# A change to a kernel

A Trainium2 kernel in raw Bass. Each change is traced through the code before it is run; then its result is given, and at the end why.

## The inputs

From the reference program:

~~~python
D_MODEL = 2048
BATCH = 1
SEQ = 512
DEPTH = 1
N_MIXERS = 3
D_INNER = D_MODEL
DIFF_HEADS = 8
DIFF_QK_DIM = D_INNER // (2 * DIFF_HEADS)
DIFF_V_DIM = 2 * DIFF_QK_DIM
MOBA_HEADS = 16
MOBA_HEAD_DIM = D_INNER // MOBA_HEADS
MOBA_BLOCK = 256
MOBA_TOPK = 3
MOBA_Q_CHUNK = 32
FOX_HEADS = 16
FOX_HEAD_DIM = D_INNER // FOX_HEADS
FORGET_W_SCALE = 0.1
FORGET_B_MIN = 2.0
FORGET_B_MAX = 5.0
REL_BUCKETS = 32
REL_MAX_DIST = 128
REL_HEADS = 16
Q_BLOCK = 128
LN_EPS = 1e-5
RMS_EPS = 1e-5
NEG = -1e30
DN_ALPHA = (2.0 * DEPTH) ** 0.25
DN_BETA = (8.0 * DEPTH) ** -0.25
kernel_name = "hybrid_diff_moba_fox_deepnorm"
~~~

The reference program's inputs, by name, type and shape:

~~~text
x: float32 [1, 512, 2048]
rel_bias: float32 [32, 16]
w_in_0: float32 [2048, 8192]
lam_q1_0: float32 [128]
lam_k1_0: float32 [128]
lam_q2_0: float32 [128]
lam_k2_0: float32 [128]
subln_g_0: float32 [256]
w_out_0: float32 [2048, 2048]
ln_g_0: float32 [2048]
ln_b_0: float32 [2048]
w_in_1: float32 [2048, 8192]
w_out_1: float32 [2048, 2048]
ln_g_1: float32 [2048]
ln_b_1: float32 [2048]
w_in_2: float32 [2048, 8208]
b_f_2: float32 [16]
w_out_2: float32 [2048, 2048]
ln_g_2: float32 [2048]
ln_b_2: float32 [2048]
w_in_3: float32 [2048, 8192]
lam_q1_3: float32 [128]
lam_k1_3: float32 [128]
lam_q2_3: float32 [128]
lam_k2_3: float32 [128]
subln_g_3: float32 [256]
w_out_3: float32 [2048, 2048]
ln_g_3: float32 [2048]
ln_b_3: float32 [2048]
~~~

## The kernel

This version passes the check below. Parts that the changes do not touch are left out, as marked.

~~~python
from contextlib import ExitStack
import math
import concourse.bass as bass
import numpy as np
from concourse import mybir
ALU = mybir.AluOpType
ACT = mybir.ActivationFunctionType
F32 = mybir.dt.float32
F32R = mybir.dt.float32r
P = 128
SEQ = 512
D = 2048
PAIRS = 8
PW = D // PAIRS
HD = PW // 2
ST = SEQ // P
XK = 2
KT = D // P
X_UNITS = [slice(0, 1), slice(1, 2), *(slice(k, k + XK) for k in range(2, KT, XK))]
QK = 4
QUARTERS = 4 * 4
VZ = 2 * 4
VK = KT // (QUARTERS - VZ)
QE = QK * PW
FK = QK // 2
EARLY = 4
RING = 4
LEAD = RING - 1
B = 32
A_TILES = ST * (ST + 1) // 2
A_EARLY = A_TILES - ST
NC = 512
CHUNKS = D // NC
OK = QE // NC
OQ = KT // OK
BUCKETS = 32
BIAS_W = 640
WARM = 8
SCALE = float(HD) ** -0.5
LAM_INIT = 0.8 - 0.6 * math.exp(-0.3 * 0)
ALPHA = 2.0 ** 0.25
EPS = 1e-5
MASKED = -1e30
LOWEST = -3.0e38
def diff_layer(nc, x, rel_bias, lam_q1, lam_k1, lam_q2, lam_k2, subln_g, ln_g, ln_b, x_cols, w_in_tiles,
               w_out_tiles, out):
    with ExitStack() as ctx:
        def sb(name, shape, dt=F32):
            return ctx.enter_context(nc.sbuf_tensor(name, shape, dt))
        def sem(name):
            return ctx.enter_context(nc.semaphore(name))
        xg_split = sb("xg_split", [P, 2, KT, SEQ], F32R)
        big = sb("big", [P, D * ST])
        r_rows = big[:].rearrange("p (s d) -> p s d", s=ST)
        g = big[:].rearrange("p (k s) -> p k s", k=KT)
        x_raw = g
        w_raw = sb("w_raw", [P, RING, QE])
        w_split = sb("w_split", [P, RING, 2, QE], F32R)
        operands = sb("operands", [P, 8 * QE], F32R)
        qT = operands[:, 0:2 * QE].rearrange("p (l h s) -> p l h s", l=2, h=2)
        kT = operands[:, 2 * QE:4 * QE].rearrange("p (l h s) -> p l h s", l=2, h=2)
        v = operands[:, 4 * QE:6 * QE].rearrange("p (l t e) -> p l t e", l=2, t=ST)
        aT = operands[:, 6 * QE:8 * QE].rearrange("p (b l s) -> p b l s", b=2, l=2)
        w_late = operands[:].rearrange("p (q l e) -> p q l e", q=4, l=2)
        g_early = operands[:, 0:4 * QE].rearrange("p (l k s) -> p l k s", l=2, k=EARLY)
        scratch = sb("scratch", [P, 2 * D])
        logits = scratch[:, 0:1024].rearrange("p (h s) -> p h s", h=2)
        aT_late = scratch[:, 0:ST * P].rearrange("p (n c) -> p n c", n=ST)
        gT = scratch[:, 0:1024].rearrange("p (t e c) -> p t e c", t=ST, e=2)
        silu_z = scratch[:, 1024:2048].rearrange("p (t e) -> p t e", t=ST)
        a_rows = scratch[:, 2048:2048 + A_TILES * P].rearrange("p (n c) -> p n c", n=A_TILES)
        gated = scratch[:, 2048:3072].rearrange("p (t e) -> p t e", t=ST)
        sq_junk = scratch[:, 3072:3072 + PW]
        gated_tiles = scratch[:, 2048:3072].rearrange("p (t e c) -> p t e c", t=ST, e=2)
        aT_early = scratch[:, 3328:3328 + A_EARLY * P].rearrange("p (n c) -> p n c", n=A_EARLY)
        lam_vecs = scratch[:, 1024:1024 + 4 * HD].rearrange("p (i n) -> p i n", i=4)
        lam_prod = scratch[:, 1536:1536 + 2 * HD].rearrange("p (i n) -> p i n", i=2)
        bias_line = scratch[0:16, 2048:2048 + BIAS_W]
        ln_g_all, ln_b_all = scratch[:, 0:D], scratch[:, D:2 * D]
        bias = sb("bias", [P, 2, SEQ])
        x_res = sb("x_res", [P, ST, NC])
        z_rows = x_res[:, 0:2].rearrange("p a (b e) -> p (a b) e", e=PW)
        ones = sb("ones", [P, P])
        table = sb("table", [16, BUCKETS])
        lam_sum = sb("lam_sum", [P, 2])
        lam_exp = sb("lam_exp", [P, 2])
        lam_diff = sb("lam_diff", [P, 1])
        neg_lam = sb("neg_lam", [P, 1])
        sub_raw = sb("sub_raw", [P, 2])
        sub_g = sb("sub_g", [P, 2])
        minus_half = sb("minus_half", [P, 1])
        row_max = sb("row_max", [P, 2])
        neg_max = sb("neg_max", [P, 2])
        row_sum = sb("row_sum", [P, 2])
        inv_sum = sb("inv_sum", [P, ST, 2])
        mix = sb("mix", [P, 1])
        sq_sum = sb("sq_sum", [P, ST])
        mean_sq = sb("mean_sq", [P, ST])
        rms = sb("rms", [P, ST])
        o_scale = sb("o_scale", [P, ST])
        stats = sb("stats", [P, ST, CHUNKS, 6])
        mean_var = sb("mean_var", [P, ST, 2])
        var_eps = sb("var_eps", [P, ST])
        r_std = sb("r_std", [P, ST])
        shift = sb("shift", [P, ST])
        line_dram = nc.dram_tensor("bias_lines", (16, BIAS_W), F32, kind="Internal")
        bias_dram = nc.dram_tensor("bias_by_distance", (16, P, BIAS_W), F32, kind="Internal")
        proj = ctx.enter_context(nc.psum_tensor("proj", [P, 4, 512], F32))
        att = ctx.enter_context(nc.psum_tensor("att", [P, 4, 512], F32))
        scores_of_tile = (att[:, 2].rearrange("p (h l s) -> p h l s", h=2, l=2),
                          att[:, 3].rearrange("p (h s) -> p h s", h=2), att[:, 0:2], att[:, 2:4])
        av = att[:, 2:4].rearrange("p b (l e) -> p b l e", l=2)
        g_banks, b_banks = proj, att
        def bank_cols(banks, cols):
            return banks[:, cols.start // NC:cols.stop // NC].rearrange("p b n -> p (b n)")
        x_loaded = [sem(f"x_loaded{i}") for i in range(len(X_UNITS))]
        raw_loaded = [sem(f"raw_loaded{i}") for i in range(RING)]
        small_loaded = sem("small_loaded")
        sub_loaded = sem("sub_loaded")
        table_loaded = sem("table_loaded")
        line_stored = sem("line_stored")
        bias_spread = sem("bias_spread")
        bias_loaded = sem("bias_loaded")
        res_loaded = sem("res_loaded")
        ln_loaded = sem("ln_loaded")
        out_stored = sem("out_stored")
        ones_ready = sem("ones_ready")
        consts_ready = sem("consts_ready")
        bias_line_ready = sem("bias_line_ready")
        lam_step = sem("lam_step")
        sub_ready = sem("sub_ready")
        lam_sums = sem("lam_sums")
        lam_exped = sem("lam_exped")
        first_loaded = sem("first_loaded")
        third_loaded = sem("third_loaded")
        third_hi = sem("third_hi")
        third_ready = sem("third_ready")
        first_q_hi = sem("first_q_hi")
        first_k_hi = sem("first_k_hi")
        first_ready = sem("first_ready")
        xT_hi = sem("xT_hi")
        xT_ready = sem("xT_ready")
        w_hi = sem("w_hi")
        w_ready = sem("w_ready")
        quarter_done = sem("quarter_done")
        q_hi = sem("q_hi")
# ... lines 147 to 169 left out
        o_ready = sem("o_ready")
        sq_ready = sem("sq_ready")
# ... lines 172 to 192 left out
        TOTAL = PAIRS * QUARTERS
        def ring(n):
            return n % RING
        def chunk_part(p, j):
            if isinstance(p, int) and p == 0:
                return j % 2, j // 2
            return j // QK, j % QK
        def a_tiles(t):
            return slice(t * (t + 1) // 2, (t + 1) * (t + 2) // 2)
        def turned_a(t):
            return aT_late if t == ST - 1 else aT_early[:, a_tiles(t)]
        def x_unit_of(k):
            return next(i for i, tiles in enumerate(X_UNITS) if tiles.start <= k < tiles.stop)
        def first_view(k, c, part):
            n = (k % FK * 2 + c) * PW
            return w_split[:, k // FK, part, n:n + PW]
        def first_raw(c):
            return w_raw[:, 0, c * PW:(c + 1) * PW]
        SECOND = slice(2 * PW, QE)
        def split_view(n_static, part):
            return w_split[:, ring(n_static), part]
        def out_split_view(n, part):
            return w_late[:, n - LAST, part] if LAST <= n < LAST + RING else split_view(n, part)
        def out_splits(c, i):
            n = TOTAL + c * OQ + i + LEAD
            if n < LAST:
                return [n]
            return {LAST: [LAST, LAST + 1, LAST + 2], LAST + 1: [LAST + 3, LAST + 4],
                    LAST + 2: [LAST + 5, LAST + 6], LAST + 3: [LAST + 7]}.get(n, [])
        def load_res(eng, c):
            eng.dma_start(x_res[:], x[0, :, c * NC:(c + 1) * NC].rearrange("(s p) d -> p s d", p=P)
                          ).then_inc(res_loaded, 16)
        block = ctx.enter_context(nc.Block())
        @block.sync
        def _(sp):
            def load_x(i):
                tiles = X_UNITS[i]
                sp.dma_start(x_raw[:, tiles], x_cols[:, tiles]).then_inc(x_loaded[i], 16)
            def load_in(p, j):
                if not (isinstance(p, int) and p == 0 and j < RING):
                    sp.wait_ge(w_ready, p * QUARTERS + (j - RING + 1))
                if j < VZ:
                    c, part = chunk_part(p, j)
                    tile = p * QUARTERS + c * QK + part
                else:
                    tile = p * QUARTERS + j
                sp.dma_start(w_raw[:, ring(j)], w_in_tiles[bass.ds(tile * P, P), :]
                             ).then_inc(raw_loaded[ring(j)], 16)
            def load_out(c, i):
                n = TOTAL + c * OQ + i
                tile = c * OQ + i
                sp.wait_ge(w_ready, n - RING + 1)
                sp.dma_start(w_raw[:, ring(n)], w_out_tiles[tile * P:(tile + 1) * P, :]
                             ).then_inc(raw_loaded[ring(n)], 16)
            load_x(0)
            sp.dma_start(w_raw[:, 0, 0:2 * PW], w_in_tiles[0:P, 0:2 * PW]).then_inc(first_loaded, 16)
            load_x(1)
            sp.dma_start(w_raw[:, 0, SECOND], w_in_tiles[0:P, SECOND]).then_inc(raw_loaded[0], 16)
            load_x(2)
            sp.dma_start(w_raw[:, 1, 0:2 * PW], w_in_tiles[QK * P:(QK + 1) * P, 0:2 * PW]).then_inc(third_loaded, 16)
            sp.dma_start(w_raw[:, 1, SECOND], w_in_tiles[QK * P:(QK + 1) * P, SECOND]).then_inc(raw_loaded[1], 16)
            load_x(3)
# ... lines 255 to 286 left out
        def _(pool):
            nc.gpsimd.memset(minus_half[:], -0.5).then_inc(consts_ready, 1)
            def spread_bias(p):
                heads = slice(2 * p, 2 * p + 2)
                pool.dma_start(bias_dram.ap()[heads].rearrange("h q w -> q h w"),
                               line_dram.ap()[heads].unsqueeze(0).to_broadcast([P, 2, BIAS_W])).then_inc(bias_spread, 16)
# ... lines 293 to 302 left out
            pool.wait_ge(consts_ready, 1)
            for p in range(PAIRS):
                pool.wait_ge(bias_spread, 16 * (p + 1))
                if p:
                    pool.wait_ge(max_ready, 2 * ST * p)
                pool.dma_start(bias[:], bass.AP(bias_dram, 2 * p * P * BIAS_W + P - 1,
                                                [[BIAS_W - 1, P], [P * BIAS_W, 2], [1, SEQ]])).then_inc(bias_loaded, 16)
                if p + 1 < PAIRS:
                    spread_bias(p + 1)
                for t in range(ST):
                    n = ST * p + t + 1
                    pool.wait_ge(sq_ready, n)
                    nc.gpsimd.tensor_scalar(mean_sq[:, t:t + 1], sq_sum[:, t:t + 1], 1.0 / PW, EPS,
                                            ALU.mult, ALU.add).then_inc(mean_ready, 1)
                    pool.wait_ge(mean_ready, n)
                    nc.gpsimd.tensor_tensor(rms[:, t:t + 1], mean_sq[:, t:t + 1], minus_half[:],
                                            ALU.pow).then_inc(rms_ready, 1)
            for s in range(ST):
                pool.wait_ge(var_ready, s + 1)
                nc.gpsimd.tensor_tensor(r_std[:, s:s + 1], var_eps[:, s:s + 1], minus_half[:],
                                        ALU.pow).then_inc(r_std_ready, 1)
                for i, cols in enumerate(POOL_PIECES):
                    part = r_rows[:, s, cols]
                    pool.wait_ge(act_normed, len(POOL_PIECES) * s + i + 1)
                    nc.gpsimd.tensor_tensor(part, part, ln_g_all[:, cols], ALU.mult).then_inc(pool_scaled, 1)
                    pool.wait_ge(pool_scaled, len(POOL_PIECES) * s + i + 1)
                    nc.gpsimd.tensor_tensor(part, part, ln_b_all[:, cols], ALU.add).then_inc(pool_rows_ready, 1)
        @block.scalar
        def _(act):
            def split_hi_at(p, j):
                a = j + LEAD
                act.wait_ge(raw_loaded[ring(a)], p * (16 * QUARTERS // RING) + 16 * (a // RING + 1))
                if not (isinstance(p, int) and p == 0 and j == 0):
                    act.wait_ge(quarter_done, p * QUARTERS + j)
                nc.scalar.activation(split_view(a, 0), w_raw[:, ring(a)], ACT.Copy).then_inc(w_hi, 1)
            def xT_split(i):
                act.wait_ge(x_loaded[i], 16)
                nc.scalar.activation(xg_split[:, 0, X_UNITS[i]], x_raw[:, X_UNITS[i]], ACT.Copy).then_inc(xT_hi, 1)
            def q_chunk(p):
                act.wait_ge(quarter_done, 7 if isinstance(p, int) and p == 0 else p * QUARTERS + QK)
                nc.scalar.activation(qT[:, 0], proj[:, 0:2], ACT.Copy, scale=SCALE).then_inc(q_hi, 1)
            def k_chunk(p):
                act.wait_ge(quarter_done, p * QUARTERS + VZ)
                for e in range(2):
                    nc.scalar.activation(kT[:, 0, e], proj[:, 2 + e], ACT.Copy).then_inc(k_hi, 1)
            def vz_tiles(p):
                for s in range(ST):
                    if s < ST - 1:
                        act.wait_ge(vz_done, p * (ST - 1) + s + 1)
                    else:
                        act.wait_ge(quarter_done, (p + 1) * QUARTERS)
                    nc.scalar.activation(silu_z[:, s], proj[:, s, PW:2 * PW], ACT.Exp, scale=-1.0)
                    nc.scalar.activation(z_rows[:, s], proj[:, s, PW:2 * PW], ACT.Copy)
                    nc.scalar.activation(v[:, 0, s], proj[:, s, 0:PW], ACT.Copy).then_inc(vz_hi, 1)
            def exps(p, t):
                act.wait_ge(neg_max_ready, p * ST + t + 1)
                for h in range(2):
                    e = logits[:, h, 0:(t + 1) * P]
                    nc.scalar.activation(e, e, ACT.Exp, bias=neg_max[:, h:h + 1],
                                         accum_out=row_sum[:, h:h + 1]).then_inc(exp_ready, 1)
            def aT_split(p, t):
                if not (isinstance(p, int) and p == 0 and t < 2):
                    act.wait_ge(av_done, p * ST + t - 1)
                act.wait_ge(aT_done, 2 * p + (1 if t < ST - 1 else 2))
                nc.scalar.activation(aT[:, t % 2, 0, 0:(t + 1) * P], turned_a(t).rearrange("p n c -> p (n c)"),
                                     ACT.Copy).then_inc(aT_hi, 1)
            def copy_low(p, t):
                if t == 0:
                    act.wait_ge(aT_done, 2 * p + 2)
                act.wait_ge(av_done, p * ST + t + 1)
                nc.scalar.activation(gated[:, t], av[:, t % 2, 1], ACT.Copy).then_inc(low_copied, 1)
            def norm(p, t):
                act.wait_ge(o_ready, p * ST + t + 1)
                nc.scalar.activation(sq_junk, gated[:, t], ACT.Square, scale=inv_sum[:, t, 0:1],
                                     accum_out=sq_sum[:, t:t + 1]).then_inc(sq_ready, 1)
            def g_copy(p):
                act.wait_ge(nT_done, p + 1)
                for e in range(2):
                    dst = g[:, bass.ds(p * 2 + e, 1)]
                    last = nc.scalar.activation(dst.rearrange("p k (t s) -> p (k t) s", t=ST), gT[:, :, e], ACT.Copy,
                                                scale=sub_g[:, e:e + 1])
                last.then_inc(g_ready, 1)
            def late_steps(p, j):
                if 1 <= j <= 4:
                    copy_low(p, j - 1)
                if j in (1, 2):
                    aT_split(p, j + 1)
                if 1 <= j <= 4:
                    norm(p, j - 1)
                if j == 6:
                    g_copy(p)
            def slot(p, j, late):
                if j == VZ:
                    k_chunk(p)
                split_hi_at(p, j)
                if late:
                    late_steps(p - 1, j)
                if j == (7 if isinstance(p, int) and p == 0 else 4):
                    q_chunk(p)
                if 10 <= j < 14:
                    exps(p, j - 10)
                if j == 14:
                    aT_split(p, 0)
                    aT_split(p, 1)
            def g_early_hi():
                act.wait_ge(g_ready, PAIRS - 1)
                act.wait_ge(scores_done, PAIRS * ST)
                for i in range(EARLY // 2):
                    nc.scalar.activation(g_early[:, 0, 2 * i:2 * i + 2], g[:, 2 * i:2 * i + 2],
                                         ACT.Copy).then_inc(g_hi, 1)
            def first_split(i):
                act.wait_ge(raw_loaded[i], 16)
                nc.scalar.activation(split_view(i, 0), w_raw[:, i], ACT.Copy).then_inc(w_hi, 1)
            def second_split(i):
                act.wait_ge(raw_loaded[i], 16)
                nc.scalar.activation(w_split[:, i, 0, SECOND], w_raw[:, i, SECOND], ACT.Copy).then_inc(w_hi, 1)
            xT_split(0)
            act.wait_ge(first_loaded, 16)
            nc.scalar.activation(first_view(0, 1, 0), first_raw(1), ACT.Copy).then_inc(first_k_hi, 1)
            xT_split(1)
            second_split(0)
            xT_split(2)
            act.wait_ge(third_loaded, 16)
            nc.scalar.activation(w_split[:, 1, 0, 0:2 * PW], w_raw[:, 1, 0:2 * PW], ACT.Copy).then_inc(third_hi, 1)
            second_split(1)
            xT_split(3)
            xT_split(4)
            first_split(2)
            for j in range(QUARTERS):
                slot(0, j, False)
                if j in (1, 3):
                    xT_split(j + 4)
                    xT_split(j + 5)
                if j == 4:
                    act.wait_ge(lam_sums, 2)
                    nc.scalar.activation(lam_exp[:], lam_sum[:], ACT.Exp).then_inc(lam_exped, 1)
                    act.wait_ge(sub_ready, 1)
            vz_tiles(0)
            with act.Fori(1, PAIRS - 1) as p:
                for j in range(QUARTERS):
                    slot(p, j, True)
                vz_tiles(p)
            for j in range(QUARTERS):
                slot(PAIRS - 1, j, True)
                if j == 14:
                    g_early_hi()
            vz_tiles(PAIRS - 1)
            def g_split_hi(i):
                if i == OQ - 1:
                    act.wait_ge(g_ready, PAIRS)
                else:
                    act.wait_ge(g_ready, PAIRS - 1)
                act.wait_ge(quarter_done, TOTAL)
                nc.scalar.activation(xg_split[:, 0, 2 * i:2 * i + 2], g[:, 2 * i:2 * i + 2],
                                     ACT.Copy).then_inc(g_hi, 1)
            for c in range(CHUNKS):
                for i in range(OQ):
                    if c == 0 and i in G_STEPS:
                        g_split_hi(G_STEPS[i])
                    for n in out_splits(c, i):
                        act.wait_ge(raw_loaded[ring(n)], 16 * (n // RING + 1))
                        if n < LAST:
# ... lines 465 to 483 left out
            for s in range(ST):
# ... lines 485 to 490 left out
                for cols in POOL_PIECES:
                    part = r_rows[:, s, cols]
                    nc.scalar.activation(part, part, ACT.Identity, scale=r_std[:, s:s + 1],
                                         bias=shift[:, s:s + 1]).then_inc(act_normed, 1)
                for i, cols in enumerate(POOL_PIECES):
# ... lines 496 to 498 left out
        def _(dve):
            def split_lo_at(p, j):
                a = j + LEAD
                dve.wait_ge(w_hi, p * QUARTERS + a + 1)
                nc.vector.tensor_tensor(split_view(a, 1), w_raw[:, ring(a)],
                                        split_view(a, 0).bitcast(F32), ALU.subtract).then_inc(w_ready, 1)
            def xT_split(i):
                dve.wait_ge(xT_hi, i + 1)
                tiles = X_UNITS[i]
                nc.vector.tensor_tensor(xg_split[:, 1, tiles], x_raw[:, tiles], xg_split[:, 0, tiles].bitcast(F32),
                                        ALU.subtract).then_inc(xT_ready, 1)
            def q_chunk(p):
                dve.wait_ge(q_hi, p + 1)
                nc.vector.scalar_tensor_tensor(qT[:, 1], proj[:, 0:2], SCALE, qT[:, 0].bitcast(F32),
                                               ALU.mult, ALU.subtract).then_inc(q_moved, 1)
            def k_chunk(p):
                for e in range(2):
                    dve.wait_ge(k_hi, 2 * p + e + 1)
                    nc.vector.tensor_tensor(kT[:, 1, e], proj[:, 2 + e], kT[:, 0, e].bitcast(F32),
                                            ALU.subtract).then_inc(k_moved, 1)
            def vz_tiles(p):
                for s in range(ST):
                    dve.wait_ge(vz_hi, p * ST + s + 1)
                    nc.vector.tensor_tensor(v[:, 1, s], proj[:, s, 0:PW], v[:, 0, s].bitcast(F32),
                                            ALU.subtract).then_inc(vz_moved, 1)
                turn_a_late(p)
            def silu(p, t):
                part = silu_z[:, t]
                dve.wait_ge(vz_hi, p * ST + t + 1)
                nc.vector.tensor_scalar(part, part, 1.0, None, ALU.add).then_inc(z_denom, 1)
                dve.wait_ge(z_denom, p * ST + t + 1)
                nc.vector.reciprocal(part, part).then_inc(z_inv, 1)
                dve.wait_ge(z_inv, p * ST + t + 1)
                nc.vector.tensor_tensor(part, part, z_rows[:, t], ALU.mult).then_inc(silu_ready, 1)
            def logits_of(p, t):
                dve.wait_ge(scores_done, p * ST + t + 1)
                if not (isinstance(p, int) and p == 0 and t == 0):
                    dve.wait_ge(a_ready, p * ST + t)
                if t == 0:
                    dve.wait_ge(bias_loaded, p * 16 + 16)
                    if not (isinstance(p, int) and p == 0):
                        dve.wait_ge(g_ready, p)
                scores = scores_of_tile[t][:, :, 0] if t == 0 else scores_of_tile[t]
                if t == 0:
                    nc.vector.tensor_tensor(logits[:, :, 0:P], scores_of_tile[0][:, :, 1], bias[:, :, (ST - 1) * P:SEQ],
                                            ALU.add).then_inc(low_added, 1)
                    dve.wait_ge(low_added, p + 1)
                dve.sem_inc(tile_begun, 1)
                for h in range(2):
                    nc.vector.tensor_tensor_reduce(
                        out=logits[:, h, 0:(t + 1) * P], in0=scores[:, h, 0:(t + 1) * P],
                        in1=logits[:, h, 0:P] if t == 0 else bias[:, h, (ST - 1 - t) * P:SEQ],
                        scale=1.0, scalar=LOWEST,
                        op0=ALU.add, op1=ALU.max, accum_out=row_max[:, h:h + 1]).then_inc(max_ready, 1)
                dve.wait_ge(max_ready, (p * ST + t + 1) * 2)
                nc.vector.tensor_scalar(neg_max[:], row_max[:], -1.0, None, ALU.mult).then_inc(neg_max_ready, 1)
            def combine(p, t):
                n = p * ST + t + 1
                dve.wait_ge(exp_ready, n * 2)
                nc.vector.reciprocal(inv_sum[:, t], row_sum[:]).then_inc(inv_ready, 1)
                dve.wait_ge(inv_ready, n)
                nc.vector.scalar_tensor_tensor(mix[:], row_sum[:, 0:1], neg_lam[:], inv_sum[:, t, 1:2],
                                               ALU.mult, ALU.mult).then_inc(mix_ready, 1)
                dve.wait_ge(mix_ready, n)
                cols = slice(0, (t + 1) * P)
                nc.vector.scalar_tensor_tensor(a_rows[:, a_tiles(t)].rearrange("p n c -> p (n c)"),
                                               logits[:, 1, cols], mix[:],
                                               logits[:, 0, cols], ALU.mult, ALU.add).then_inc(a_ready, 1)
            def turn(dst, src):
                for i in range(P // B):
                    for j in range(P // B):
                        last = nc.vector.transpose(dst[j * B:(j + 1) * B, ..., i * B:(i + 1) * B],
                                                   src[i * B:(i + 1) * B, ..., j * B:(j + 1) * B])
                return last
            def turn_a_early(p):
                dve.wait_ge(a_ready, p * ST + ST - 1)
                if not (isinstance(p, int) and p == 0):
                    dve.wait_ge(aT_ready, p * ST)
                turn(aT_early, a_rows[:, 0:A_EARLY]).then_inc(aT_done, 1)
            def turn_a_late(p):
                dve.wait_ge(a_ready, p * ST + ST)
                turn(aT_late, a_rows[:, A_EARLY:A_TILES]).then_inc(aT_done, 1)
            def turn_gated(p):
                dve.wait_ge(gated_ready, p * ST + ST)
                turn(gT, gated_tiles).then_inc(nT_done, 1)
            def aT_split(p, t):
                dve.wait_ge(aT_hi, p * ST + t + 1)
                cols = slice(0, (t + 1) * P)
                nc.vector.tensor_tensor(aT[:, t % 2, 1, cols], turned_a(t).rearrange("p n c -> p (n c)"),
                                        aT[:, t % 2, 0, cols].bitcast(F32), ALU.subtract).then_inc(aT_ready, 1)
            def add_low(p, t):
                dve.wait_ge(low_copied, p * ST + t + 1)
                nc.vector.tensor_tensor(gated[:, t], av[:, t % 2, 0], gated[:, t], ALU.add).then_inc(o_ready, 1)
            def gate(p, t):
                n = p * ST + t + 1
                dve.wait_ge(rms_ready, n)
                nc.vector.tensor_tensor(o_scale[:, t:t + 1], rms[:, t:t + 1], inv_sum[:, t, 0:1],
                                        ALU.mult).then_inc(o_scale_ready, 1)
                dve.wait_ge(o_scale_ready, n)
                dve.wait_ge(silu_ready, n)
                nc.vector.scalar_tensor_tensor(gated[:, t], gated[:, t], o_scale[:, t:t + 1], silu_z[:, t],
                                               ALU.mult, ALU.mult).then_inc(gated_ready, 1)
            def late_steps(p, j):
                if j == 0:
                    silu(p, 0)
                    silu(p, 1)
                if 1 <= j <= 4:
                    add_low(p, j - 1)
                if j in (1, 2):
                    aT_split(p, j + 1)
                    silu(p, j + 1)
                if 1 <= j <= 4:
                    gate(p, j - 1)
                if j == 4:
                    turn_gated(p)
            def slot(p, j, late):
                if j == VZ:
                    k_chunk(p)
                if 10 <= j < 13:
                    logits_of(p, j - 10)
                if j == 13:
                    combine(p, 2)
                    logits_of(p, 3)
                split_lo_at(p, j)
                if late:
                    late_steps(p - 1, j)
                if j in (10, 11):
                    combine(p, j - 10)
                if j == (7 if isinstance(p, int) and p == 0 else 4):
                    q_chunk(p)
                if j == 13:
                    turn_a_early(p)
                if j == 14:
                    combine(p, 3)
                if j == 15:
                    aT_split(p, 0)
                    aT_split(p, 1)
            def g_early_lo():
                for i in range(EARLY // 2):
                    dve.wait_ge(g_hi, i + 1)
                    nc.vector.tensor_tensor(g_early[:, 1, 2 * i:2 * i + 2], g[:, 2 * i:2 * i + 2],
                                            g_early[:, 0, 2 * i:2 * i + 2].bitcast(F32),
                                            ALU.subtract).then_inc(g_split, 1)
            def first_split(i):
                dve.wait_ge(w_hi, i + 1)
                nc.vector.tensor_tensor(split_view(i, 1), w_raw[:, i], split_view(i, 0).bitcast(F32),
                                        ALU.subtract).then_inc(w_ready, 1)
            def second_split(i):
                dve.wait_ge(w_hi, i + 1)
                nc.vector.tensor_tensor(w_split[:, i, 1, SECOND], w_raw[:, i, SECOND],
                                        w_split[:, i, 0, SECOND].bitcast(F32), ALU.subtract).then_inc(w_ready, 1)
            nc.vector.memset(ones[:], 1.0).then_inc(ones_ready, 1)
            dve.wait_ge(first_loaded, 16)
            nc.vector.tensor_copy(first_view(0, 0, 0), first_raw(0)).then_inc(first_q_hi, 1)
            xT_split(0)
            for c, hi in enumerate((first_q_hi, first_k_hi)):
                dve.wait_ge(hi, 1)
                nc.vector.tensor_tensor(first_view(0, c, 1), first_raw(c), first_view(0, c, 0).bitcast(F32),
                                        ALU.subtract).then_inc(first_ready, 1)
            xT_split(1)
            second_split(0)
            xT_split(2)
            dve.wait_ge(third_hi, 1)
            nc.vector.tensor_tensor(w_split[:, 1, 1, 0:2 * PW], w_raw[:, 1, 0:2 * PW],
                                    w_split[:, 1, 0, 0:2 * PW].bitcast(F32), ALU.subtract).then_inc(third_ready, 1)
            second_split(1)
            xT_split(3)
            xT_split(4)
            first_split(2)
            for j in range(QUARTERS):
                slot(0, j, False)
                if j in (1, 3):
                    xT_split(j + 4)
                    xT_split(j + 5)
                if j == 2:
                    dve.wait_ge(small_loaded, 64)
                    for i in range(2):
                        nc.vector.tensor_tensor_reduce(
                            out=lam_prod[:, i], in0=lam_vecs[:, i], in1=lam_vecs[:, 2 + i], scale=1.0, scalar=0.0,
                            op0=ALU.mult, op1=ALU.add, accum_out=lam_sum[:, i:i + 1]).then_inc(lam_sums, 1)
                    dve.wait_ge(sub_loaded, 32)
                    nc.vector.tensor_scalar(sub_g[:], sub_raw[:], 1.0 - LAM_INIT, None, ALU.mult).then_inc(sub_ready, 1)
                if j == 4:
                    dve.wait_ge(lam_exped, 1)
                    nc.vector.tensor_tensor(lam_diff[:], lam_exp[:, 1:2], lam_exp[:, 0:1],
                                            ALU.subtract).then_inc(lam_step, 1)
# ... lines 685 to 698 left out
            def g_split_lo(i):
                dve.wait_ge(g_hi, EARLY // 2 + G_ORDER.index(i) + 1)
                tiles = slice(2 * i, 2 * i + 2)
                nc.vector.tensor_tensor(xg_split[:, 1, tiles], g[:, tiles], xg_split[:, 0, tiles].bitcast(F32),
                                        ALU.subtract).then_inc(g_split, 1)
            def out_banks(c):
                return proj if c % 2 == 0 else att
            def residual(c, s):
                dve.wait_ge(res_loaded, 16 * (c + 1))
                nc.vector.scalar_tensor_tensor(r_rows[:, s, c * NC:(c + 1) * NC], x_res[:, s], ALPHA,
                                               out_banks(c)[:, s], ALU.mult, ALU.add).then_inc(r_ready, 1)
                dve.wait_ge(r_ready, ST * c + s + 1)
                nc.vector.bn_stats(stats[:, s, c], r_rows[:, s, c * NC:(c + 1) * NC]).then_inc(stats_ready, 1)
# ... lines 712 to 759 left out
        def _(pe):
            def mm(dst, lhsT, rhs, start, stop):
                return nc.tensor.matmul(dst, lhsT, rhs, start=start, stop=stop, skip_group_check=True)
# ... lines 763 to 792 left out
                opening = isinstance(p, int) and p == 0
                pe.wait_ge(w_ready, p * QUARTERS + j + 1)
                if part == 0 and not opening:
                    pe.wait_ge(vz_moved, p * ST - 2 + 2 * c)
                w = [split_view(j, l).rearrange("p (k n) -> p k n", k=QK) for l in range(2)]
                for kk in range(QK):
                    k = part * QK + kk
                    x_hi, x_lo = xg_split[:, 0, k], xg_split[:, 1, k]
                    first, final = k == 0, k == KT - 1
                    if opening and c == 0 and k == X_UNITS[x_unit_of(k)].start:
                        pe.wait_ge(xT_ready, x_unit_of(k) + 1)
                    for e in range(2):
                        cols = slice(e * P, (e + 1) * P)
                        dst = proj[:, 2 * c + e]
                        mm(dst, w[0][:, kk, cols], x_hi, first, False)
                        mm(dst, w[0][:, kk, cols], x_lo, False, False)
                        last = mm(dst, w[1][:, kk, cols], x_hi, False, final)
                last.then_inc(quarter_done, 1)
            def vz_part(p, j):
                part = j - VZ
                pe.wait_ge(w_ready, p * QUARTERS + j + 1)
                w = [split_view(j, l).rearrange("p (k n) -> p k n", k=VK) for l in range(2)]
                for s in range(ST):
                    if part == 0:
                        if s == 0:
                            pe.wait_ge(q_moved, p + 1)
                        elif s >= 2:
                            pe.wait_ge(k_moved, 2 * p + s - 1)
                    rows = slice(s * P, (s + 1) * P)
                    dst = proj[:, s]
                    for kk in range(VK):
                        k = part * VK + kk
                        x_hi, x_lo = xg_split[:, 0, k, rows], xg_split[:, 1, k, rows]
                        mm(dst, x_hi, w[0][:, kk], k == 0, False)
                        mm(dst, x_hi, w[1][:, kk], False, False)
                        last = mm(dst, x_lo, w[0][:, kk], False, k == KT - 1)
                    if s == ST - 1:
                        last.then_inc(quarter_done, 1)
                    elif j == QUARTERS - 1:
                        last.then_inc(vz_done, 1)
            def scores_of(p, t):
                if t == 0:
                    pe.wait_ge(k_moved, 2 * p + 2)
                    if not (isinstance(p, int) and p == 0):
                        pe.wait_ge(o_ready, p * ST)
                if t == ST - 1:
                    pe.wait_ge(max_ready, p * (2 * ST) + 4)
                n = (t + 1) * P
                rows = slice(t * P, (t + 1) * P)
                for h in range(2):
                    if t == 0:
                        dst = scores_of_tile[t][:, h, 0]
                        mm(scores_of_tile[t][:, h], qT[:, 0, h, rows], kT[:, :, h, 0:n], True, False)
                    else:
                        dst = scores_of_tile[t][:, h, 0:n]
                        mm(dst, qT[:, 0, h, rows], kT[:, 0, h, 0:n], True, False)
                        mm(dst, qT[:, 0, h, rows], kT[:, 1, h, 0:n], False, False)
                    last = mm(dst, qT[:, 1, h, rows], kT[:, 0, h, 0:n], False, True)
                last.then_inc(scores_done, 1)
            def weigh_v(p, t):
                pe.wait_ge(aT_ready, p * ST + t + 1)
                pe.wait_ge(vz_moved, p * ST + t + 1)
                if t >= 2:
                    pe.wait_ge(o_ready, p * ST + t - 1)
                dst = av[:, t % 2]
                cols = [slice(kt * P, (kt + 1) * P) for kt in range(t + 1)]
                mm(dst, aT[:, t % 2, 0, cols[0]], v[:, :, 0], True, False)
                for kt in range(t + 1):
                    last = mm(dst[:, 0], aT[:, t % 2, 1, cols[kt]], v[:, 0, kt], False, t == 0)
                for kt in range(1, t + 1):
                    last = mm(dst, aT[:, t % 2, 0, cols[kt]], v[:, :, kt], False, kt == t)
                last.then_inc(av_done, 1)
            def late_inserts(p, j):
                if j in (0, 2):
                    weigh_v(p, j)
                    weigh_v(p, j + 1)
            def own_inserts(p, j):
                if j in (9, 11):
                    scores_of(p, j - 9)
                    scores_of(p, j - 8)
            pe.wait_ge(ones_ready, 1)
            for i in range(WARM):
                nc.tensor.matmul(att[:, 3, 0:P], ones[:], ones[:], start=True, stop=True)
            first_quarters()
            for j in range(QUARTERS):
                if j >= VZ:
                    vz_part(0, j)
                elif j > 1:
                    quarter(0, j)
                own_inserts(0, j)
            with pe.Fori(1, PAIRS) as p:
                for j in range(QUARTERS):
                    if j < VZ:
                        quarter(p, j)
                    else:
                        vz_part(p, j)
                    late_inserts(p - 1, j)
                    own_inserts(p, j)
            def out_product(c, i, s, w_hi_part, w_lo_part, first, final):
                dst = (proj if c % 2 == 0 else att)[:, s]
                for kk in range(OK):
                    k = i * OK + kk
                    rows = slice(s * P, (s + 1) * P)
                    src = g_early if c < 2 and k < EARLY else xg_split
                    g_hi_part, g_lo_part = src[:, 0, k, rows], src[:, 1, k, rows]
                    wh = w_hi_part.rearrange("p (k n) -> p k n", k=OK)[:, kk]
                    wl = w_lo_part.rearrange("p (k n) -> p k n", k=OK)[:, kk]
                    mm(dst, g_hi_part, wh, first and kk == 0, False)
                    mm(dst, g_hi_part, wl, False, False)
                    last = mm(dst, g_lo_part, wh, False, final and kk == OK - 1)
                return last
            for step, (c, i) in enumerate(OUT_ORDER[:(CHUNKS - 1) * OQ]):
                n = TOTAL + step
                pe.wait_ge(w_ready, n + 1)
                if c == 0:
                    pe.wait_ge(g_split, i + 1)
                elif c == 1 and i == 0:
                    pe.wait_ge(o_ready, PAIRS * ST)
                elif i == 0:
                    pe.wait_ge(g_split, len(G_ORDER) + EARLY // 2)
                    pe.wait_ge(r_ready, ST)
                for s in range(ST):
                    if c == 0 and i == 0:
                        pe.wait_ge(vz_moved, (PAIRS - 1) * ST + s + 1)
                    last = out_product(c, i, s, split_view(n, 0), split_view(n, 1), i == 0, i == OQ - 1)
                last.then_inc(quarter_done, 1)
                if c == 0:
                    late_inserts(PAIRS - 1, i)
            pe.wait_ge(r_ready, 2 * ST)
            for s in range(ST):
                for i in range(OQ):
                    n = LAST + i
                    if s == 0:
                        pe.wait_ge(w_ready, n + 1)
                    last = out_product(CHUNKS - 1, i, s, out_split_view(n, 0), out_split_view(n, 1),
                                       i == 0, i == OQ - 1)
                last.then_inc(tile_done, 1)
LAST = PAIRS * QUARTERS + (CHUNKS - 1) * OQ
OUT_ORDER = [(c, i) for c in range(CHUNKS) for i in range(OQ)]
OUT_ORDER[OQ - 1], OUT_ORDER[OQ] = OUT_ORDER[OQ], OUT_ORDER[OQ - 1]
G_STEPS = {i: i + 2 for i in range(OQ - 3)}
G_REST = [OQ - 1, 0, 1]
G_ORDER = [*G_STEPS.values(), *G_REST]
VECTOR_PIECES = [slice(c * NC, (c + 1) * NC) for c in range(CHUNKS - 1)]
POOL_PIECES = [slice(6 * D // 8, 7 * D // 8), slice(7 * D // 8, D)]
def _bucket_runs():
    dist = SEQ - 1 - np.arange(SEQ)
    n = np.maximum(dist, 1).astype(np.float32)
    exact = BUCKETS // 2
    large = exact + (np.log(n / np.float32(exact)) / np.float32(math.log(128 / exact))
                     * np.float32(BUCKETS - exact)).astype(np.int32)
    bucket = np.where(dist < exact, dist, np.minimum(large, BUCKETS - 1)).tolist()
    edges = [0, *(i for i in range(1, SEQ) if bucket[i] != bucket[i - 1]), SEQ]
    return [(bucket[a], slice(a, b)) for a, b in zip(edges, edges[1:])]
BUCKET_RUNS = _bucket_runs()
_INS = ["x", "rel_bias", "lam_q1_0", "lam_k1_0", "lam_q2_0", "lam_k2_0", "subln_g_0", "ln_g_0", "ln_b_0"]
def kernel(**inputs):
    import numpy as _np
    import concourse.bacc as _bacc
    from concourse import mybir as _mybir
    from concourse.bass_utils import run_bass_kernel_spmd as _run
    nc = _bacc.Bacc("TRN2", target_bir_lowering=False, num_devices=1)
    arrays, args = {}, []
    for name in _INS:
        a = _np.ascontiguousarray(inputs[name])
        arrays[f"in_{name}_dram"] = a
        args.append(nc.dram_tensor(f"in_{name}_dram", a.shape, _mybir.dt.from_np(a.dtype), kind="ExternalInput").ap())
    cols = _np.ascontiguousarray(inputs["x"][0].reshape(SEQ, KT, P).transpose(2, 1, 0))
    arrays["x_cols_dram"] = cols
    args.append(nc.dram_tensor("x_cols_dram", cols.shape, _mybir.dt.from_np(cols.dtype), kind="ExternalInput").ap())
    w = inputs["w_in_0"].reshape(KT, P, 4, PAIRS, PW)
    qk = w[:, :, :2].reshape(4, QK, P, 2, PAIRS, PW).transpose(4, 3, 0, 2, 1, 5).reshape(PAIRS, VZ, P, QE)
    vz = w[:, :, 2:].reshape(KT // VK, VK, P, 2, PAIRS, PW).transpose(4, 0, 2, 1, 3, 5).reshape(PAIRS, VZ, P, QE)
    w_in = _np.concatenate([qk, vz], axis=1)
    first = w_in[0, [0, QK]].reshape(2, P, 2, FK, PW).transpose(2, 1, 3, 0, 4)
    w_in[0, [0, QK]] = first.reshape(2, P, QE)
    w_out = inputs["w_out_0"].reshape(OQ, OK, P, CHUNKS, NC).transpose(3, 0, 2, 1, 4)
    w_out = _np.stack([w_out[c, i] for c, i in OUT_ORDER])
    for name, tiles in (("w_in_tiles", w_in), ("w_out_tiles", w_out)):
        a = _np.ascontiguousarray(tiles).reshape(-1, QE)
        arrays[f"{name}_dram"] = a
        args.append(nc.dram_tensor(f"{name}_dram", a.shape, _mybir.dt.from_np(a.dtype), kind="ExternalInput").ap())
    args.append(nc.dram_tensor("out_dram", (1, SEQ, D), _mybir.dt.float32, kind="ExternalOutput").ap())
    diff_layer(nc, *args)
    r = _run(nc, [arrays], core_ids=[0])
    return r.results[0]["out_dram"]
~~~

## The check

Each version is built for the chip and then run in the instruction-level simulator with its race detector on. The run must end, and the outputs must be finite and agree with the reference within bounds. A version can fail by a data race, a semaphore race, a deadlock, NaN or inf, wrong values, a read of memory that it has not written, or a refusal by the build. The simulator fills memory that was never written with NaN and refuses most reads of bytes that still belong to an earlier tile.

## Change 1, to the kernel above

~~~diff
--- before.py
+++ after.py
@@ -70,7 +70,7 @@
         silu_z = scratch[:, 1024:2048].rearrange("p (t e) -> p t e", t=ST)
         a_rows = scratch[:, 2048:2048 + A_TILES * P].rearrange("p (n c) -> p n c", n=A_TILES)
         gated = scratch[:, 2048:3072].rearrange("p (t e) -> p t e", t=ST)
-        sq_junk = scratch[:, 3072:3072 + PW]
+        sq_junk = [scratch[:, 3072 + i * PW:3072 + (i + 1) * PW] for i in range(2)]
         gated_tiles = scratch[:, 2048:3072].rearrange("p (t e c) -> p t e c", t=ST, e=2)
         aT_early = scratch[:, 3328:3328 + A_EARLY * P].rearrange("p (n c) -> p n c", n=A_EARLY)
         lam_vecs = scratch[:, 1024:1024 + 4 * HD].rearrange("p (i n) -> p i n", i=4)
@@ -373,7 +373,7 @@
                 nc.scalar.activation(gated[:, t], av[:, t % 2, 1], ACT.Copy).then_inc(low_copied, 1)
             def norm(p, t):
                 act.wait_ge(o_ready, p * ST + t + 1)
-                nc.scalar.activation(sq_junk, gated[:, t], ACT.Square, scale=inv_sum[:, t, 0:1],
+                nc.scalar.activation(sq_junk[t % 2], gated[:, t], ACT.Square, scale=inv_sum[:, t, 0:1],
                                      accum_out=sq_sum[:, t:t + 1]).then_inc(sq_ready, 1)
             def g_copy(p):
                 act.wait_ge(nT_done, p + 1)
@@ -383,12 +383,14 @@
                                                 scale=sub_g[:, e:e + 1])
                 last.then_inc(g_ready, 1)
             def late_steps(p, j):
-                if 1 <= j <= 4:
-                    copy_low(p, j - 1)
-                if j in (1, 2):
-                    aT_split(p, j + 1)
-                if 1 <= j <= 4:
-                    norm(p, j - 1)
+                tiles = AV_STEPS.get(j - 1, ())
+                for t in tiles:
+                    copy_low(p, t)
+                if j == 1:
+                    aT_split(p, 2)
+                    aT_split(p, 3)
+                for t in tiles:
+                    norm(p, t)
                 if j == 6:
                     g_copy(p)
             def slot(p, j, late):
@@ -602,13 +604,16 @@
                 if j == 0:
                     silu(p, 0)
                     silu(p, 1)
-                if 1 <= j <= 4:
-                    add_low(p, j - 1)
+                tiles = AV_STEPS.get(j - 1, ())
+                for t in tiles:
+                    add_low(p, t)
+                if j == 1:
+                    aT_split(p, 2)
+                    aT_split(p, 3)
                 if j in (1, 2):
-                    aT_split(p, j + 1)
                     silu(p, j + 1)
-                if 1 <= j <= 4:
-                    gate(p, j - 1)
+                for t in tiles:
+                    gate(p, t)
                 if j == 4:
                     turn_gated(p)
             def slot(p, j, late):
@@ -863,9 +868,9 @@
                     last = mm(dst, aT[:, t % 2, 0, cols[kt]], v[:, :, kt], False, kt == t)
                 last.then_inc(av_done, 1)
             def late_inserts(p, j):
-                if j in (0, 2):
-                    weigh_v(p, j)
-                    weigh_v(p, j + 1)
+                if j in AV_STEPS:
+                    for t in AV_STEPS[j]:
+                        weigh_v(p, t)
             def own_inserts(p, j):
                 if j in (9, 11):
                     scores_of(p, j - 9)
@@ -927,6 +932,7 @@
                     last = out_product(CHUNKS - 1, i, s, out_split_view(n, 0), out_split_view(n, 1),
                                        i == 0, i == OQ - 1)
                 last.then_inc(tile_done, 1)
+AV_STEPS = {0: (0, 1), 3: (2, 3)}
 LAST = PAIRS * QUARTERS + (CHUNKS - 1) * OQ
 OUT_ORDER = [(c, i) for c in range(CHUNKS) for i in range(OQ)]
 OUT_ORDER[OQ - 1], OUT_ORDER[OQ] = OUT_ORDER[OQ], OUT_ORDER[OQ - 1]
~~~

### Trace

1. Hunks in diff order.
 - `sq_junk` becomes a list of two views: [0] = scratch 3072:3328, [1] = scratch 3328:3584.
 - `norm` writes `sq_junk[t % 2]`.
 - ACT `late_steps`: `copy_low` and `norm` of tiles 0,1 at j=1 and of 2,3 at j=4; `aT_split` of 2 and 3 both at j=1.
 - DVE `late_steps`: `add_low` and `gate` grouped the same way; both `aT_split` at j=1; `silu` stays at j=1,2.
 - PE `late_inserts`: `weigh_v` 2,3 moves from j=2 to j=3.
 - New module name `AV_STEPS`.
 Semaphores involved: av_done, low_copied, o_ready, aT_hi, aT_ready, sq_ready, gated_ready. PSUM: att banks 2 and 3.

2. Names and operands. `AV_STEPS = {0: (0, 1), 3: (2, 3)}` is assigned at module level below `diff_layer`, but read only when that function runs from `kernel`. The `get(j - 1, ())` calls take Python ints even inside `Fori`, since j comes from `range`. Each `sq_junk` entry is a [128, 256] fp32 SBUF view, like the old one. No allocation grows.

3. Does `sq_junk[1]` land on live bytes? `aT_early` begins at 3328 and holds six tiles of 128 columns, so it ends at 4096. The new view covers its tiles 0 and 1: all of t=0 and the first half of t=1 (`a_tiles(1)` is 1:3). Tile row t=2 is 3:6, columns 3712:4096, outside. The overlap is real, so the readers must be ordered.

4. Readers before `norm(p, 1)`. ACT reads t=0,1 at j=14, and DVE reads them at j=15 of pair p. `norm(p,1)` waits `o_ready >= 4p+2`. That increment is `add_low(p,1)`, which waits low_copied 4p+2. `copy_low(p,1)` in turn waits av_done 4p+2. `weigh_v(p,1)` waits `aT_ready, p * ST + t + 1` = 4p+2, the completion of DVE's `aT_split(p,1)`, which itself waited aT_hi 4p+2 from ACT. Thus both readers have completed. The chain uses completion increments, as the Trainium skill's PSUM page asks.

5. Does a still-unread part of `aT_early` suffer? `aT_split(p,2)` on ACT and DVE reads 3712:4096; `norm(p,1)` and `norm(p,3)` stop at 3584. Disjoint, whatever the timing.

6. The next writer is `turn_a_early(p+1)`, DVE slot 13. Its printed waits (a_ready, aT_ready) do not name norm. However, DVE has already run `gate(p,3)` in slot 4, which waits `rms_ready` 4p+4. Pool raises that after mean_ready, after `sq_ready` 4p+4, which is attached to `norm(p,3)`. So DVE has observed completion of both writes to `sq_junk[1]`. For pair 0 the gate runs in pair 1, j=1 and 4, before its j=13.

7. `sq_junk[0]` at 3072:3328 overlies a_rows tiles 8 and 9. `turn_a_late(p)` reads them, raising aT_done to 2p+2, and `copy_low(p,0)` waits `aT_done, 2 * p + 2` before any norm of that pair. The same wait covers `copy_low(p,1)`, now earlier, whose `gated[:,1]` overlies a_rows. The next a_rows write is `combine(p+1,0)` in DVE slot 10, after the gates. Closed.

8. aT double buffer. `aT_split(p,2)` writes `aT[:,0]` after `act.wait_ge(av_done, p * ST + t - 1)` = 4p+1, so `weigh_v(p,0)` is done. `aT_split(p,3)` waits 4p+2 and takes `aT[:,1]`. DVE's low halves follow aT_hi 4p+3 and 4p+4. Moving both ahead of the norms removes no wait.

9. aT_late, columns 0:512, is read by `aT_split(p,3)` at j=1. gT overlays it, written by `turn_gated` at DVE j=4. DVE's own read raises aT_ready 4p+4; `weigh_v(p,3)` waits for that, and av_done 4p+4 leads through copy_low, add_low, norm and gate to gated_ready 4p+4, which `turn_gated` waits for. ACT's read preceded aT_hi 4p+4. Ordered.

10. PSUM banks. `av[:,0]` is bank 2, `av[:,1]` bank 3. The PSUM page makes any two engines in one bank and quadrant a collision, reads included. `copy_low(1)` on bank 3 may run beside `add_low(0)` on bank 2: separate. `add_low(1)` waits low_copied 4p+2. `weigh_v(2)` waits o_ready 4p+1 before rewriting bank 2, and `weigh_v(3)` waits 4p+2 before bank 3. `copy_low(2)` can meet `weigh_v(3)`, but on different banks. The next scores wait `o_ready, p * ST` before bank 2.

11. Could the grouping deadlock? Take pair index p=1 with late pair 0.
 - PE runs quarter(1,0), then weigh_v 0,1 after aT_ready 1,2 from slot 15 of pair 0.
 - ACT slot 1 waits quarter_done 17, copies 0 and 1 (av_done 1,2), splits 2 and 3, then waits o_ready 1.
 - DVE slot 1 adds 0 and 1 after low_copied 1,2, splits 2 and 3 after aT_hi 3,4, runs silu(2), then gates 0 and 1 through Pool. ACT's norm needs only add_low, issued before DVE's gates, so no circle forms.
 - PE at j=3 finds aT_ready 3,4 and o_ready 1,2, all made in slot 1. Quarters 1 to 3 need w_ready at most 20, raised by DVE slot 0.
 - Slot 4: ACT waits quarter_done 20 and av_done 3,4. PE needs nothing from slot 4 before those.

12. A late t=2,3 and the v buffer: v is overwritten by ACT `vz_tiles(p)` after vz_done or quarter_done from part 15 of the next pair. Weigh_v at j=3 is earlier PE work, and the tensor engine page states matmuls complete in program order. Pair p=7 behaves like p=1 here.

13. silu counts. DVE does silu 0,1 at j=0, 2 at j=1, 3 at j=2; gates 2,3 come at j=4. The semaphore order stays 0,1,2,3, as do o_ready, sq_ready and gated_ready, each raised by one engine; Pool's loop t=0..3 consumes sq_ready in that order.

14. Tail for pair 7. PE calls `late_inserts(PAIRS - 1, i)` for c=0, so weigh_v 2,3 follow (0,3). The swapped (1,0) at step 7 waits `o_ready, PAIRS * ST`, still after that. Step 3 needs g_split 4 and w_ready 132, with G_STEPS giving tile pair 3 at i=1. The ACT and DVE tail calls of the late steps lie partly in left-out lines, as do the ln and residual loads; `first_quarters` is likewise left out. None is guessed at. The printed PE side needs no later product before those weigh_v calls.

15. Forecast: the riskiest access is `sq_junk[1]` over `aT_early`. Readers are closed by `pe.wait_ge(aT_ready, p * ST + t + 1)` through av_done and o_ready, and the next writer by `dve.wait_ge(rms_ready, n)`. Grouping keeps every producer ahead of its consumer. No printed fault remains; the left-out tail is the residual doubt, so the version is expected to pass.

Verdict before the run: it passes the check (chance of passing: 90 in 100).

### Result

The version passed the check. It also gave the right result on a Trainium2 chip.

## Why change 1 passed

A near version failed with a data race:

~~~text
RaceCondition: Single-core race (core 0)
WRITE(scratch) without proper synchronization with prior op WRITE(scratch) which is Activation instruction #63, but this WRITE is only synchronized with Activation instructions through #60.
Prior Instruction I-767 : ACT Activation wait:S[o_ready]>=R[Activation_tmp_750] out=[dt.float32@scratch_set+3072:[[4096, 128], [1, 256]], dt.float32@sq_sum_set:[[4, 128], [1, 1]]] in=[dt.float32@scratch_set+2048:[[4096, 128], [1, 256]], 0, dt.float32@inv_sum_set:[[8, 128], [1, 1]], 0] func=ActivationFunctionType.Square  update:S[sq_ready]++1
[cut]
~~~

From that version to this one:

~~~diff
--- before.py
+++ after.py
@@ -71,5 +71,5 @@
         a_rows = scratch[:, 2048:2048 + A_TILES * P].rearrange("p (n c) -> p n c", n=A_TILES)
         gated = scratch[:, 2048:3072].rearrange("p (t e) -> p t e", t=ST)
-        sq_junk = scratch[:, 3072:3072 + PW]
+        sq_junk = [scratch[:, 3072 + i * PW:3072 + (i + 1) * PW] for i in range(2)]
         gated_tiles = scratch[:, 2048:3072].rearrange("p (t e c) -> p t e c", t=ST, e=2)
         aT_early = scratch[:, 3328:3328 + A_EARLY * P].rearrange("p (n c) -> p n c", n=A_EARLY)
@@ -374,5 +374,5 @@
             def norm(p, t):
                 act.wait_ge(o_ready, p * ST + t + 1)
-                nc.scalar.activation(sq_junk, gated[:, t], ACT.Square, scale=inv_sum[:, t, 0:1],
+                nc.scalar.activation(sq_junk[t % 2], gated[:, t], ACT.Square, scale=inv_sum[:, t, 0:1],
                                      accum_out=sq_sum[:, t:t + 1]).then_inc(sq_ready, 1)
             def g_copy(p):
~~~

The easiest break was write after write on the `norm` scratch output. In the kernel before the change, DVE ran `add_low(p,t+1)` after `gate(p,t)`. That gate waits `dve.wait_ge(rms_ready, n)`, which follows `sq_ready` through Pool, so each `o_ready` wait also proved the previous Square complete.

Grouping issues `add_low` 0 and 1 before either gate. `norm(p,1)` waits only `o_ready` 4p+2, which does not cover `norm(p,0)`. With a single `sq_junk`, both write 3072.

The near version's message names I-767, a Square with output at `scratch_set+3072` and input at 2048, so t=0. The later write was synchronized with ACT only through #60, not #63. The message is cut before it names that write. Counted in the printed ACT order, #63 is `norm(0,0)` and #60 is `copy_low(0,1)`, which is as far as the `o_ready` wait of `norm(0,1)` reaches. The rule, from the message, is that ACT issue order alone does not order these two writes.

`sq_junk[t % 2]` separates neighbours. Reuse stays ordered: `norm(p,2)` waits `o_ready` 4p+3, and `add_low(p,2)` follows `gate(p,0)`, which waited `rms_ready` 4p+1. Tiles 1 and 3 work alike. The second half overlies `aT_early`; its earlier readers are closed by `pe.wait_ge(aT_ready, p * ST + t + 1)`, followed by av_done, low_copied and o_ready.

The trace in hindsight. The forecast was right, but no step compares one `norm` with the next, which is what the second buffer exists for. Steps 3 to 6 did close the other real risk, the overlap of 3328:3584 with `aT_early`.

Step 6 passes over a writer in "The next writer is `turn_a_early(p+1)`": after `norm(p,1)` the next writer of `sq_junk[1]` is `norm(p,3)`. It is ordered because `add_low(p,3)` follows `gate(p,1)`, which waits `rms_ready` 4p+2. Step 7 likewise passes over `norm(p,2)` on `sq_junk[0]`.

Step 12's "part 15" is mislabelled: it is `vz_part` at j=15, whose `part = j - VZ` is 7; the ordering it argues still holds. Recounted, the other figures hold, among them 3712:4096, w_ready 20 and 132, and g_split 4. Step 14 rested partly on left-out tail lines; the pass settles that doubt for the simulator, and the chip run gave the right result.

To carry over. When steps of successive tiles are grouped on an engine, check whether two back-to-back instructions now write one throwaway output, and whether the second's wait still implies that the first completed. If the output is alternated, trace the ordering at distance two and the bytes the new half overlies.
